# A change to a kernel

A Trainium2 kernel in raw Bass. Each change is traced through the code before it is run; then its result is given, and at the end why.

## The inputs

From the reference program:

~~~python
D_MODEL = 1024
BATCH = 1
SEQ = 256
DEPTH = 2
CHUNK = 64
Q_BLOCK = 128
MEM_LEN = 256
GMLP_BLOCK = 128
A_GROUPS = 4
A_CH = 128
A_WIDTH = A_GROUPS * A_CH
B_HEADS = 4
B_HEAD_DIM = 128
B_WIDTH = B_HEADS * B_HEAD_DIM
C_HEADS = 4
C_QK_DIM = 64
C_V_DIM = 2 * C_QK_DIM
C_WIDTH = C_HEADS * C_V_DIM
D_GROUPS = 8
D_WIDTH = 512
CONV_W = 3
EVEN_IN = 2 * A_WIDTH + 3 * B_WIDTH + B_HEADS
ODD_IN = 2 * (2 * C_HEADS * C_QK_DIM) + C_WIDTH + 3 * D_WIDTH
EVEN_MIX = A_WIDTH + B_WIDTH
ODD_MIX = C_WIDTH + D_WIDTH
M_HEADS = 4
M_HEAD_DIM = D_MODEL // M_HEADS
D_FF = 2816
N_EXPERTS = 8
TOP_K = 2
D_FF_EXPERT = 3584
REL_BUCKETS = 32
REL_MAX_DIST = 128
EPS = 1e-6
N_EVEN = (DEPTH + 1) // 2
N_ODD = DEPTH // 2
HEAD_DIM = 128
RET_HEADS = D_MODEL // (2 * HEAD_DIM)
RET_DK = HEAD_DIM
RET_DV = HEAD_DIM
HGRN_HEADS = D_MODEL // (2 * HEAD_DIM)
HGRN_DK = HEAD_DIM
HGRN_DV = HEAD_DIM
RET_WIDTH = RET_HEADS * RET_DV
HGRN_WIDTH = HGRN_HEADS * HGRN_DV
RET_QK_W = RET_HEADS * RET_DK
def setup_inputs(seed=0):
    out = dict(first_inputs(seed))
    for name, value in second_inputs(seed + 1).items():
        if name != "x":
            out[name + "_2"] = value
    return out
def setup_inputs(seed=0):
    import zlib
    import numpy as np
    out = dict(_drawn_inputs(seed))
    spreads = {}
    factors = {'norm_mem_q': 3.057,
     'norm_mem_kv': 3.335,
     'diff_lambda_q1': 5.048,
     'ret_norm_w_2': 8.0,
     'hgrn_norm_w_2': 8.0,
     'hgrn_lb_logits_2': 8.0,
     'norm1_w_2': 5.809,
     'norm2_w_2': 6.62,
     'ada_b_2': 3.301,
     'conv_b_2': 34.26,
     'final_norm_w_2': 7.366}
    for name, (base, spread) in spreads.items():
        noise = np.random.default_rng([zlib.crc32(name.encode()), seed]).standard_normal(out[name].shape)
        drawn = base * np.exp(spread * noise) if base else spread * noise
        out[name] = __import__('jax').numpy.asarray(drawn.astype(out[name].dtype))
    for name, factor in factors.items():
        out[name] = (out[name] * factor).astype(out[name].dtype)
    return out
~~~

## The kernel

This version passes the check below. Parts that the changes do not touch are left out, as marked.

~~~python
from contextlib import ExitStack
import math
import numpy as np
import concourse.bass as bass
from concourse import mybir
ACT = mybir.ActivationFunctionType
ALU = mybir.AluOpType
F32 = mybir.dt.float32
F32R = mybir.dt.float32r
I32 = mybir.dt.int32
AX = mybir.AxisListType
P = 128
D = 1024
KB = D // P
S = 256
NT = S // P
CHUNK = 64
H = 4
EPS = 1e-6
D_FF = 2816
FB = D_FF // P
NE = 8
FE = 3584
FBE = FE // P
CAP = 128
PASSES = -(-S // CAP)
# ... lines 27 to 32 stand in the diff
LN_SPLIT = 2.0 ** 63
# ... lines 34 to 54 left out
def unit_table():
# ... lines 56 to 67 left out
    def ffn(i, gate, up, dn, l):
# ... lines 69 to 87 left out
    before = len(units)
# ... lines 89 to 150 left out
        self.at = {}
        self.turn = {}
    def plan(self, key, n, banks=range(8)):
        for i in range(n):
            b = banks[self.turn.get(banks, 0) % len(banks)]
            self.turn[banks] = self.turn.get(banks, 0) + 1
            self.at[key, i] = (b, self.uses[b])
            self.uses[b] += 1
    def bank(self, key, i=0):
        return self.at[key, i][0]
    def wait_free(self, eng, key, i=0):
        b, n = self.at[key, i]
        if n:
            eng.wait_ge(self.free[b], n)
    def wait_full(self, eng, key, i=0):
        b, n = self.at[key, i]
        eng.wait_ge(self.full[b], n + 1)
    def wait_drained(self, eng, key, i=0):
        b, n = self.at[key, i]
        eng.wait_ge(self.free[b], n + 1)
    def filled(self, ins, key, i=0):
        ins.then_inc(self.full[self.at[key, i][0]], 1)
    def drained(self, ins, key, i=0):
        ins.then_inc(self.free[self.at[key, i][0]], 1)
def build(nc, w, out):
    ctx = ExitStack()
    with ctx:
# ... lines 178 to 190 left out
        xT = sb("xT", [P, KB, S])
# ... lines 192 to 195 left out
        Z, Z_r = sb_both("Z", [P, 11 * 1024])
        flog = sb("flog", [H, S])
        sg = sb("sg", [P, 2, S])
# ... lines 199 to 201 left out
        modc = sb("modc", [P, 96])
        tiny = sb("tiny", [P, 256])
        cnt_i = sb("cnt_i", [P, 1], I32)
        line = sb("line", [H, SPAN])
        bank = [ctx.enter_context(nc.psum_tensor(f"bank{i}", [P, 512], F32)) for i in range(8)]
# ... lines 207 to 210 left out
        def col(name, i, n=1):
            o = COLS[name][0] + i
            return cols[:, o:o + n]
# ... lines 214 to 217 left out
        def zs(i, n=1):
            return Z[:, i * 1024:(i + n) * 1024]
        def fm(ap, nb=4):
            return ap.rearrange("p (b s) -> p b s", b=nb)
        tcur = [0]
        def tny(n):
            a = tiny[:, tcur[0]:tcur[0] + n]
            tcur[0] += n
            return a
# ... lines 227 to 233 left out
        gA = tny(8)
# ... lines 235 to 241 left out
        den = tny(2)
        early_root = tny(1)
# ... lines 244 to 249 stand in the diff
        w_full = [sem(f"w_full{i}") for i in range(MSLOT)]
# ... lines 251 to 267 left out
        PER = dict(sq=8, sqa=1, rc=1, hrc=1, xn=8, xh=8, xl=0, mh=8, ml=8, fa=1, fb=1, fc=1, wf=1, wfh=1, vsq=1, vss=1, vrm=1, vn=1, ya=4, ws0=1,
# ... lines 269 to 275 stand in the diff
            inst -= sum(i < inst for i in ABSENT.get(name, ()))
            eng.wait_ge(sems[name], PER[name] * inst + k)
        SPLIT = {k: i for i, k in enumerate(("f", "f.out", "m0.q", "m0.out", "ffn0", "o", "o.out", "m1.q", "m1.out", "b0",
                                             "b0.out", "ffn1", "b1", "b1.out", "ffn2"))}
        low_base, n = {}, 0
        for key in SPLIT:
# ... lines 282 to 310 left out
        quarters, first_quarter, release, wu_count = [], {}, [], 0
        for nm, j in units:
# ... lines 313 to 315 left out
            last_down = nm.endswith(".d") and j == FB // 4
            for q in range(2 if last_down else 4):
# ... lines 318 to 323 stand in the diff
                    release.append((nm, 2 * j + 1))
                elif nm.endswith(".gu") or nm.endswith(".d") or nm in TOKEN_MAJOR:
                    wu_count += 1
                    release.append(("wu", wu_count))
# ... lines 328 to 334 stand in the diff
        for k, n in (("f.q", 4), ("f.f", 1), ("f.k", 4), ("line", 1), ("f.S", 4), ("nrm1", 1), ("f.v", 2), ("f.u", 2), ("spread1", 1), ("f.u2", 2),
                     ("f.vv", 2), ("f.pT", 4), ("f.gm", 4), ("f.pv", 4), ("f.res", 8)):
# ... lines 337 to 339 left out
        def plan_mem(l, i):
            for k, n in ((f"m{l}.k", 4), (f"nrm{i}", 1), (f"m{l}.k4", 4), (f"spread{i}", 1),
                         (f"m{l}.q", 8), (f"m{l}.S", 4), (f"m{l}.v", 4),
                         (f"m{l}.pT", 4), (f"m{l}.pv", 4), (f"m{l}.res", 8)):
# ... lines 344 to 360 stand in the diff
        for k, n in (("rl", 1), ("nrm6", 1), ("hm", 4), ("rp", 1)):
            G.plan(k, n)
        for k in ("nrm8", "turn8", "spread8"):
# ... lines 364 to 370 stand in the diff
                G.plan(f"b{l}.lv{lv}", 2, LO)
            for k, n in ((f"b{l}.lvx", 1), (f"b{l}.rpv", 2), (f"b{l}.hpv", 2), (f"b{l}.res", 4)):
                G.plan(k, n, LO)
            for k, n in ((f"b{l}.rv", 2), (f"b{l}.rg", 4), (f"b{l}.hg", 2), (f"hn{1 + 2 * l}", 1), (f"b{l}.hg2", 1),
                         (f"hb{1 + 2 * l}", 2), (f"b{l}.hg3", 1), (f"hn{2 + 2 * l}", 1), (f"hb{2 + 2 * l}", 2),
                         (f"b{l}.res4", 4)):
                G.plan(k, n, HI)
            for n in range(2):
# ... lines 379 to 385 stand in the diff
        xnf = xn[:, :, :].rearrange("p b s -> p (b s)")
        mhf = mhat[:, :, :].rearrange("p b s -> p (b s)")
        h_raw = Z[:, FB * S:2 * FB * S].rearrange("p (f s) -> p f s", f=FB)
        h_hi = Z_r[:, 0:FB * S].rearrange("p (f s) -> p f s", f=FB)
        h_lo = Z_r[:, FB * S:2 * FB * S].rearrange("p (f s) -> p f s", f=FB)
# ... lines 391 to 396 stand in the diff
        HE_hi, HE_lo = (Z_r[:, at + i * FBE * CAP:at + (i + 1) * FBE * CAP] for i in range(2))
# ... lines 398 to 426 left out
                eng.wait_ge(sems["wu"], n)
# ... lines 428 to 438 left out
        def gcol(i):
            return {0: lambda kb: col("norm_mix", kb), 1: lambda kb: ones[:, 0:1], 2: lambda kb: col("norm_mem_q", kb),
                    3: lambda kb: col("norm_ffn", kb), 4: lambda kb: col("norm_mix", 8 + kb),
                    5: lambda kb: col("norm_mem_q", 8 + kb), 6: lambda kb: col("norm_ffn", 8 + kb),
                    8: lambda kb: gain78[:, kb:kb + 1], 12: lambda kb: col("final2", kb)}.get(
                i, lambda kb: gA[:, kb:kb + 1])
# ... lines 445 to 536 left out
        def _(pe):
# ... lines 538 to 541 left out
            def weights(nm, j, q):
                Q = first_quarter[nm, j] + q
                pe.wait_ge(sems["wlo"], Q + 1)
                return wh(Q), raw(Q, ring_r)
            def used(mm, nm, j, q):
                key, n = release[first_quarter[nm, j] + q]
                if key == "wu":
                    mm.then_inc(sems["wu"], 1)
            def block_products(dst, hi, lo, x_hi, x_lo, have_hi, have_lo, order=range(KB)):
# ... lines 551 to 555 left out
                for n, kb in enumerate(order):
# ... lines 557 to 563 stand in the diff
                    for n in range(2):
                        hi, lo = ws[n]
# ... lines 566 to 576 stand in the diff
            def split_ready(inst):
# ... lines 578 to 592 stand in the diff
                    hi, lo = weights(nm, j, m)
                    G.wait_free(pe, key, i)
                    have_hi, have_lo = have if m == 0 else (ready, ready)
                    G.filled(block_products(bank[G.bank(key, i)][:, 0:S], hi, lo, x_hi, x_lo, have_hi, have_lo, order),
                             key, i)
            def proj_in_two(nm, key, have, order, between):
                have_hi, have_lo = have
                for half in range(2):
                    for m in range(4):
# ... lines 602 to 605 left out
                        dst = bank[G.bank(key, m)][:, 0:S]
# ... lines 607 to 618 left out
            def proj_t(nm, j, x_hi=xh, x_lo=xl, between=None):
                for q in range(4):
# ... lines 621 to 623 left out
                    for k in range(2):
                        kb = 2 * q + k
                        c = slice(k * 512, (k + 1) * 512)
                        for t in range(NT):
# ... lines 628 to 630 left out
                            dst = bank[G.bank(nm, 2 * j + t)][:, :]
# ... lines 632 to 635 left out
            def keep_busy(key, n):
                for _ in range(n):
                    pe.matmul(bank[G.bank(key)][:, 0:S], ident, const[:, 0:S], start=True, stop=True)
# ... lines 639 to 646 stand in the diff
                        W(pe, "sq", i, kb + 1)
                    for t in range(NT):
                        mm = pe.matmul(bank[G.bank(key)][:, t:t + 1], sqb(i, kb)[:, t * P:(t + 1) * P], ones[:, 0:1],
                                       start=(n == 0 and t == 0), stop=(kb == KB - 1), skip_group_check=True)
                G.filled(mm, key)
# ... lines 652 to 667 stand in the diff
            def head_norm_sums(i, sq):
# ... lines 669 to 695 left out
            def pv(i, h, v):
# ... lines 697 to 699 left out
                for kt in range(2):
                    mm = pe.matmul(bank[G.bank(key, h)][:, 0:S], v(kt), pT[:, h, kt, :],
# ... lines 702 to 719 stand in the diff
                            if g == 0:
# ... lines 721 to 725 left out
                def out_products(d, f, hi, lo):
                    dst = bank[G.bank(key, d // 2)][:, (d % 2) * S:(d % 2 + 1) * S]
# ... lines 728 to 753 left out
            dst = bank[G.bank("f.f")][:, 0:S]
# ... lines 755 to 803 left out
            def mem_attention(l, ni, smi, pvi):
# ... lines 805 to 841 left out
                have = (lambda kb: W(pe, "xh", SPLIT[f"m{l}.out"], kb + 1),
                        lambda kb: G.wait_drained(pe, f"m{l}.pv", kb // 2))
                for j in range(2):
# ... lines 845 to 852 stand in the diff
                G.wait_free(pe, "o.bm", h)
# ... lines 854 to 1011 left out
            for g in range(4):
                if g % 2 == 0:
                    pe.wait_ge(M1["ylo"], 2 * NE + 1 + g // 2)
                for k in range(2):
                    d = 2 * g + k
                    dst = bank[LAST_BANK[g]][:, k * S:(k + 1) * S]
# ... lines 1018 to 1040 left out
            G.filled(mm, "spread8")
# ... lines 1042 to 1051 stand in the diff
                for i in range(4):
# ... lines 1053 to 1134 left out
        def _(act):
            at = [0]
            def prep(n=1):
                for Q in range(at[0], at[0] + n):
                    nm, j, q = quarters[Q]
                    if Q < 2:
                        act.wait_ge(first_in[Q], 16)
                    elif q == 0 or Q == 2:
                        wait_unit(act, unit_no[nm, j])
                    if Q_MOE <= Q < Q_MOE + 4:
                        act.wait_ge(M1["used"], 4 * NU * NE)
                    elif Q >= 4:
                        wait_quarter_used(act, Q - 4)
                    act.activation(wh(Q), raw(Q), ACT.Copy).then_inc(sems["whi"], 1)
                at[0] += n
            def squares(i, src=xT, kbs=range(KB)):
                for kb in kbs:
                    wait_src(act, i, kb)
                    act.activation(sqb(i, kb), src[:, kb, :], ACT.Square).then_inc(sems["sq"], 1)
            def root(i):
                key = f"nrm{i}"
# ... lines 1156 to 1161 stand in the diff
                sqrt_table()
                squares(i)
                root(i)
            def split_x(i, base=None, kbs=range(KB)):
                for kb in kbs:
# ... lines 1167 to 1171 left out
                    ins.then_inc(sems["xh"], 1)
# ... lines 1173 to 1175 left out
                    act.activation(XH[:, b0 + b, :], fm(src)[:, b, :], ACT.Copy).then_inc(sems["xh"], 1)
# ... lines 1177 to 1180 left out
            def evac(key, i, dst, func=ACT.Copy, scale=1.0, width=S, off=0):
                G.wait_full(act, key, i)
                G.drained(act.activation(dst, bank[G.bank(key, i)][:, off:off + width], func, scale=scale), key, i)
# ... lines 1184 to 1224 left out
            act.activation(f2, f2, ACT.Ln, bias=1.0).then_inc(sems["fb"], 1)
# ... lines 1226 to 1249 left out
                act.activation(XH[:, 4 + h, :], bank[G.bank("f.pv", h)][:, 0:S], ACT.Copy).then_inc(sems["xh"], 1)
# ... lines 1251 to 1253 left out
            act.activation(lbc[:, 0:8], lbc[:, 0:8], ACT.Exp).then_inc(sems["lb2"], 1)
# ... lines 1255 to 1257 left out
            def mem_attention(l, ni, smi, pvi):
# ... lines 1259 to 1279 left out
                for h in range(H):
                    G.wait_full(act, f"m{l}.pv", h)
                    act.activation(XH[:, 2 * h:2 * h + 2, :].rearrange("p a b -> p (a b)"),
                                   bank[G.bank(f"m{l}.pv", h)][:, :], ACT.Copy).then_inc(sems["xh"], 2)
# ... lines 1284 to 1297 stand in the diff
                    G.wait_drained(act, f"ffn{i}.gu{fb // 2}", fb % 2)
                    act.activation(h_hi[:, fb, :], h_raw[:, fb, :], ACT.Copy).then_inc(sems["hh"], 1)
                def gated(fb):
                    W(act, "cv1", l, fb + 1)
                    if fb >= 2:
                        G.wait_drained(act, f"ffn{i}.gu{fb // 2 - 1}", fb % 2)
                    act.activation(sg[:, fb % 2, :], cv[:, fb % 2, :], ACT.Silu).then_inc(sems["cv2"], 1)
# ... lines 1305 to 1322 stand in the diff
                        if fb:
# ... lines 1324 to 1332 left out
            act.wait_ge(c_in, 16)
# ... lines 1334 to 1347 stand in the diff
                exps(2, True, [h])
# ... lines 1349 to 1383 left out
                .then_inc(sems["rt"], 1)
# ... lines 1385 to 1430 left out
            for l in range(2):
                if l == 0:
# ... lines 1433 to 1436 left out
                    G.drained(act.activation(sums8[:, :], bank[G.bank("nrm8")][0:2, 0:S], ACT.Copy), "nrm8")
# ... lines 1438 to 1450 stand in the diff
                act.activation(T10, z, ACT.Exp, scale=-1.0).then_inc(sems["z0"], 1)
                link(act, act.activation(T9, z, ACT.Abs), "ac")
                link(act, act.activation(T9, T9, ACT.Exp, scale=-1.0), "ac")
                act.activation(zs(8), z, ACT.Sigmoid, scale=-1.0).then_inc(sems["kk"], 1)
# ... lines 1455 to 1498 left out
        def _(dve):
            def dlink(ins):
                link(dve, ins, "dc")
            at = [0]
            waiting = [(l, j, m) for nm, j in units if nm.startswith("ada") for l in [int(nm[3])] for m in range(4)]
            def modulation():
                l, j, m = waiting.pop(0)
# ... lines 1506 to 1511 left out
                ins = dve.scalar_tensor_tensor(out=prod, in0=prod, scalar=1.0, in1=c_act[:, :], op0=ALU.mult, op1=ALU.mult,
                                               accum_out=modc[:, o:o + 1])
# ... lines 1514 to 1519 stand in the diff
            def low(n=1, rows=True):
                for Q in range(at[0], at[0] + n):
                    nm, j, q = quarters[Q]
                    dve.wait_ge(sems["whi"], Q + 1)
                    dve.tensor_tensor(raw(Q, ring_r), raw(Q), wh(Q).bitcast(F32), ALU.subtract).then_inc(sems["wlo"], 1)
                    if rows and waiting and unit_no[f"ada{waiting[0][0]}", waiting[0][1]] < unit_no[nm, j]:
                        modulation()
                at[0] += n
            def add_squares(i, kbs):
                for kb in kbs:
                    W(dve, "sq", i, kb + 1)
                    ins = dve.tensor_tensor(sqb(i, 0), sqb(i, 0), sqb(i, kb), ALU.add)
# ... lines 1532 to 1534 left out
                        dlink(ins)
# ... lines 1536 to 1541 stand in the diff
                g = gcol(i)
                for kb in range(KB):
                    dve.scalar_tensor_tensor(out=dst[:, kb, :], in0=src[:, kb, :], scalar=g(kb),
                                             in1=bank[G.bank(key)][:, 0:S], op0=ALU.mult, op1=ALU.mult)\
                        .then_inc(sems["xn"], 1)
                W(dve, "xn", i, KB)
                if not hold:
                    G.drained(dve.memset(tiny[:, 255:256], 0.0), key)
            def norm(i, src=xT, dst=xn):
                norm_column(i)
                norm_apply(i, src, dst)
            def x_low(inst, base=None):
                for kb in range(KB):
                    W(dve, "xh", SPLIT[inst], kb + 1)
                    hi = XH[:, kb, :].bitcast(F32)
                    if base is None:
                        ins = dve.tensor_tensor(xn_r[:, kb, :], xn[:, kb, :], hi, ALU.subtract)
# ... lines 1559 to 1562 left out
                    ins.then_inc(sems["xl"], 1)
# ... lines 1564 to 1567 left out
                        .then_inc(sems["xl"], 1)
# ... lines 1569 to 1574 left out
            def evac(key, i, dst, width=S):
                G.wait_full(dve, key, i)
                G.drained(dve.tensor_copy(dst, bank[G.bank(key, i)][:, 0:width]), key, i)
# ... lines 1578 to 1685 left out
            dve.tensor_tensor(lbc[:, 4:8], l1, lbc[:, 8:12], ALU.subtract).then_inc(sems["lb1"], 1)
# ... lines 1687 to 1709 left out
            def mem_attention(l, ni, smi, pvi):
# ... lines 1711 to 1728 left out
                for h in range(H):
                    W(dve, "xh", SPLIT[f"m{l}.out"], 2 * h + 2)
                    G.drained(dve.tensor_tensor(xn_r[:, 2 * h:2 * h + 2, :].rearrange("p a b -> p (a b)"),
                                                bank[G.bank(f"m{l}.pv", h)][:, :],
                                                XH[:, 2 * h:2 * h + 2, :].rearrange("p a b -> p (a b)").bitcast(F32),
# ... lines 1734 to 1739 stand in the diff
                        add_squares(3 + 3 * l, [m - 1] if m == 5 else [5, 6])
                    if m < 4 or (l == 0 and m < 7):
                        low(rows=m < 4)
                    if l == 1:
# ... lines 1744 to 1753 stand in the diff
                    key, f = f"ffn{i}.gu{fb // 2}", fb % 2
                    if i == 0:
# ... lines 1756 to 1763 stand in the diff
                        .then_inc(sems["hl"], 1)
                for fb in range(FB):
                    f = fb % 2
                    low()
                    if i == 0:
                        hidden(fb)
                        low()
# ... lines 1771 to 1777 stand in the diff
                        in1=cv[:, f, 1:S], op0=ALU.mult, op1=ALU.add))
                    dve.scalar_tensor_tensor(
                        out=cv[:, f, 2:S], in0=a[:, 0:S - 2], scalar=col("conv_w2", 3 * l * FB + fb),
                        in1=cv[:, f, 2:S], op0=ALU.mult, op1=ALU.add).then_inc(sems["cv1"], 1)
# ... lines 1782 to 1786 left out
                if i:
                    hidden(FB - 1)
                    hidden_low(FB - 2)
# ... lines 1790 to 1795 stand in the diff
                    b = bank[G.bank(key, g)]
                    if gate is None:
                        ins = dve.tensor_tensor(xT[:, 2 * g:2 * g + 2, :], b[:, :].rearrange("p (a s) -> p a s", a=2),
                                                xT[:, 2 * g:2 * g + 2, :], ALU.add)
                    else:
                        for k in range(2):
                            m = 2 * g + k
                            ins = dve.scalar_tensor_tensor(out=xT[:, m, :], in0=b[:, k * S:(k + 1) * S],
                                                           scalar=modc[:, gate + m:gate + m + 1], in1=xT[:, m, :],
                                                           op0=ALU.mult, op1=ALU.add)
# ... lines 1806 to 1815 stand in the diff
            modulation_done(0)
# ... lines 1817 to 1819 left out
            for h in range(H):
                G.wait_full(dve, "o.bm", h)
                b = bank[G.bank("o.bm", h)]
                dve.tensor_tensor(BM[:, h, 0, 0:P], b[:, P:S], cst("chunk_mask")[:, P:2 * P], ALU.add)
                G.drained(dve.tensor_tensor(BM[:, h, 1, :], b[:, 0:S], cst("chunk_mask"), ALU.add), "o.bm", h)
# ... lines 1825 to 1896 left out
            dlink(dve.tensor_tensor(gA, gA, col("norm1", 0, 8), ALU.mult))
# ... lines 1898 to 1921 left out
            dve.memset(tiny[:, 255:256], 0.0).then_inc(sems["r2"], 1)
            sel2, comb2 = selr.rearrange("p t e -> p (t e)"), comb.rearrange("p t e -> p (t e)")
            dve.tensor_scalar(sel2, sel2, 2.0, None, ALU.is_lt).then_inc(sems["r1"], 1)
# ... lines 1925 to 2028 left out
            dve.tensor_scalar(m8, m8, 1.0 / D, EPS, ALU.mult, ALU.add).then_inc(sems["mp"], 1)
# ... lines 2030 to 2032 left out
            def final_rows(kbs):
                for kb in kbs:
                    ins = dve.scalar_tensor_tensor(out=xT[:, kb, :], in0=xT[:, kb, :], scalar=col("norm_final", kb),
                                                   in1=bank[G.bank("spread8")][:, S:2 * S], op0=ALU.mult, op1=ALU.mult)
                    if kb == KB - 1:
                        G.drained(ins, "spread8")
            dve.wait_ge(swap_in, 16)
            dve.wait_ge(lmask_in, 16)
            for l in range(2):
                o = 48 * l
                if l == 0:
                    norm_apply(8, hold=True)
                    x_low("b0", 0)
                    for n in range(4):
                        low(1)
# ... lines 2048 to 2056 stand in the diff
                cosb = swp(LATE, "cos")
                sinb = swp(LATE, "sin")
# ... lines 2059 to 2065 left out
                dve.memset(tiny[:, 255:256], 0.0).then_inc(sems["z1"], 1)
# ... lines 2067 to 2071 left out
                dve.memset(tiny[:, 255:256], 0.0).then_inc(sems["kq"], 1)
# ... lines 2073 to 2198 left out
                dlink(dve.tensor_scalar(gA, modc[:, o + 32:o + 40], 1.0, None, ALU.add))
# ... lines 2200 to 2214 stand in the diff
    def put(name, rows):
# ... lines 2216 to 2252 left out
def expert_stream(inputs):
    gate, up, dn = (np.asarray(inputs["moe_w_" + n])[0] for n in ("gate", "up", "down"))
    gu = np.stack([a.reshape(NE, KB, P, FE // 256, 256) for a in (gate, up)], 4)
    gu = gu.transpose(0, 3, 2, 1, 4, 5).reshape(NE, FE // 256, P, 4096)
# ... lines 2257 to 2284 left out
~~~

## The check

Each version is built for the chip and then run in the instruction-level simulator with its race detector on. The run must end, and the outputs must be finite and agree with the reference within bounds. A version can fail by a data race, a semaphore race, a deadlock, NaN or inf, wrong values, a read of memory that it has not written, or a refusal by the build. The simulator fills memory that was never written with NaN and refuses most reads of bytes that still belong to an earlier tile. The race detector takes semaphore waits and drains, with what follows from them, as order. Queue order serves between TensorE's matmuls and transposes, except in the row-tile case below; on another engine it does not order a compute instruction's write after an earlier compute instruction's read, whatever the distance. It also counts as data races, when nothing orders them, two engines on one PSUM bank and 32-partition quadrant, reads included; two matmuls from different row tiles of one tiling mode into one bank and quadrant; and two Pool instructions in which different Q7 cores both read or both write the same 16 partitions, the cores being counted from each operand's start partition. A wait on an engine's compute instruction covers its earlier compute instructions. Most reads of SBUF or PSUM bytes last written under another tensor's name are refused, padding included.

## Change 1, to the kernel above

~~~diff
--- before.py
+++ after.py
@@ -27,6 +27,9 @@
 NSLOT = 6
 MSLOT = NSLOT + 1
 NADA = 12
+UW = S + 4
+PLAIN = {3: 0, 4: 1, 9: 2, 10: 3, 11: 4}
+SHIFT = {9: 24, 10: 48, 11: 72}
 LAM_INIT = 0.8 - 0.6 * math.exp(-0.3)
 NEG = -1e30
 SPAN = S + P
@@ -244,6 +247,7 @@
         both = tny(16).rearrange("p (kb i) -> p kb i", i=2)
         gain78 = tny(8)
         quad, root78 = tny(4), tny(2)
+        shifts = tny(4)
         psum_full = [sem(f"psum_full{i}") for i in range(8)]
         psum_free = [sem(f"psum_free{i}") for i in range(8)]
         G = Groups(psum_full, psum_free)
@@ -269,7 +273,7 @@
                    smax=4, sexp=4, p=4, pc=4, hsq=4, y=4, rgs=1, lam1=1, lam2=1, act0=1,
                    sg=FB, cv0=FB, cv1=FB, cv2=FB, adar=NADA, hh=FB, hl=FB, sgz=1,
                    yd=4, z0=1, z1=1, z2=1, kk=1, rot=2, dd=8, ee=8, xx=8,
-                   wu=0, whi=0, wlo=0, mp=1, mq=1, lb1=1, lb2=1, r1=1, r2=1, rt=1, kq=1, dc=0, ac=0)
+                   uh=8, ul=8, fr=1, rr=1, wu=0, whi=0, wlo=0, mp=1, mq=1, lb1=1, lb2=1, r1=1, r2=1, rt=1, kq=1, dc=0, ac=0)
         sems = {k: sem("s_" + k) for k in PER}
         ABSENT = {"sq": (7,), "sqa": (7, 8), "rc": (7,), "xn": (7,)}
         def W(eng, name, inst, k=1):
@@ -318,6 +322,8 @@
                 quarters.append((nm, j, q))
                 if last_down:
                     release.append((f"{nm[:4]}.res", 3))
+                elif nm in ("ffn1.gu", "ffn2.gu") and j == 0 and q == 0:
+                    release.append((f"{nm[:4]}.g0", 0))
                 elif nm.endswith(".gu") and q % 2:
                     release.append((f"{nm}{j}", q // 2))
                 elif nm in TOKEN_MAJOR and q == 3:
@@ -328,7 +334,6 @@
                 else:
                     release.append((psum_key(nm), 4 * j + q))
         Q_MOE = first_quarter[units[U_MOE]]
-        EXPOSED = (3, 4, 9, 10, 11)
         LO, HI = range(0, 4), range(4, 8)
         G.plan("nrm0", 1)
         G.plan("spread0", 1)
@@ -344,17 +349,26 @@
                 G.plan(k, n)
             for n in range(4):
                 G.at[f"m{l}.k", 4 + n] = G.at[f"m{l}.k4", n]
-        def plan_ffn(i, ni):
-            G.plan(f"nrm{ni}", 1)
-            G.plan(f"spread{ni}", 1)
-            for j in range(FB // 2):
+        def plan_ffn(i, ni, res):
+            if i:
+                G.plan(f"ffn{i}.g0", 1, (G.bank(res, 0),))
+            first = G.bank(res, 1 if i else 0)
+            G.plan(f"ffn{i}.gu0", 1, (first,))
+            G.plan(f"nrm{ni}", 1, (G.bank(res, 4),))
+            G.plan(f"spread{ni}", 1, (G.bank(res, 5),))
+            G.turn[LO] = first + 1
+            G.plan(f"ffn{i}.gu0b", 1, LO)
+            G.at[f"ffn{i}.gu0", 1] = G.at[f"ffn{i}.gu0b", 0]
+            for j in range(1, FB // 2):
                 G.plan(f"ffn{i}.gu{j}", 2, LO)
             G.plan(f"ffn{i}.res", 4, HI)
         plan_mem(0, 2)
-        plan_ffn(0, 3)
-        G.plan("nrm4", 1)
-        G.plan("spread4", 1)
-        for k, n in (("o.q", 4), ("o.k", 4), ("o.bm", 4), ("o.SA", 4), ("o.v", 2), ("o.SB", 4), ("o.h", 4),
+        plan_ffn(0, 3, "m0.res")
+        G.plan("o.q", 4, LO)
+        G.plan("nrm4", 1, (4,))
+        G.plan("spread4", 1, (5,))
+        G.turn[range(8)] = 0
+        for k, n in (("o.k", 4), ("o.bm", 4), ("o.SA", 4), ("o.v", 2), ("o.SB", 4), ("o.h", 4),
                      ("o.gb", 4), ("o.gc", 4), ("o.pT", 4), ("o.pv", 4), ("hn0", 1), ("hb0", 2), ("o.res", 8)):
             G.plan(k, n)
         plan_mem(1, 5)
@@ -364,7 +378,16 @@
             G.plan(k, 1)
         LAST_BANK = (4, 5, 6, 7)
         for l in range(2):
-            for k, n in ((("nrm10", 1), ("spread10", 1)) if l else ()) + ((f"b{l}.hf", 4), (f"b{l}.hq", 4), (f"b{l}.rq", 4), (f"b{l}.rk", 4),
+            if l:
+                G.plan("b1.hf", 4, LO)
+                G.plan("nrm10", 1, (4,))
+                G.plan("spread10", 1, (5,))
+                G.plan("b1.hq", 4, (6, 7, 4, 0))
+                G.turn[range(8)] = 1
+            else:
+                G.plan("b0.hf", 4)
+                G.plan("b0.hq", 4)
+            for k, n in ((f"b{l}.rq", 4), (f"b{l}.rk", 4),
                          (f"b{l}.rot", 4), (f"b{l}.hi", 2), (f"b{l}.rS", 4)):
                 G.plan(k, n)
             for lv in range(8):
@@ -379,7 +402,7 @@
                 G.at[f"b{l}.hg", 2 + n] = G.at[f"b{l}.hg{2 + n}", 0]
             for n in range(4):
                 G.at[f"b{l}.res", 4 + n] = G.at[f"b{l}.res4", n]
-            plan_ffn(l + 1, 9 + 2 * l)
+            plan_ffn(l + 1, 9 + 2 * l, f"b{l}.res")
         G.plan("nrm12", 1)
         G.plan("spread12", 1)
         xnb = lambda kb: xn[:, kb, :]
@@ -391,6 +414,9 @@
         mn_hi = Z_r[:, 0:2048].rearrange("p (kb s) -> p kb s", kb=KB)
         mn_lo = swap_r[:, :].rearrange("p (kb s) -> p kb s", kb=KB)
         wf_hi, wf_lo = Z_r[:, 0:1024], Z_r[:, 1024:2048]
+        plain_hi, plain_lo = (Z_r[:, i * KB * UW:(i + 1) * KB * UW].rearrange("p (kb s) -> p kb s", kb=KB) for i in range(2))
+        roots = Z[:, 17 * S:18 * S]
+        first_rows = Z[:, 18 * S:20 * S].rearrange("p (g s) -> p g s", g=2)
         hm = zs(0, 2).rearrange("p (t d) -> p t d", t=2)
         xg = fm(zs(4, 2), KB)
         at = 2048
@@ -557,7 +583,7 @@
                     have_lo(kb)
                     mm = pe.matmul(dst, hi[:, kb * P:(kb + 1) * P], x_lo(kb), start=False, stop=(n == KB - 1))
                 return mm
-            def two_blocks(dsts, ws, x_hi, x_lo, have_hi, have_lo, one_bank=False):
+            def two_blocks(dsts, ws, x_hi, x_lo, have_hi, have_lo, one_bank=False, within=None):
                 for kb in range(KB):
                     a = slice(kb * P, (kb + 1) * P)
                     have_hi(kb)
@@ -566,11 +592,23 @@
                         pe.matmul(dsts[n], hi[:, a], x_hi(kb), start=(kb == 0 and not (one_bank and n)), stop=False,
                                   skip_group_check=one_bank)
                         pe.matmul(dsts[n], lo[:, a], x_hi(kb), start=False, stop=False, skip_group_check=one_bank)
+                    if within:
+                        within(kb)
                 for kb in range(KB):
                     have_lo(kb)
                     done = [pe.matmul(dsts[n], ws[n][0][:, kb * P:(kb + 1) * P], x_lo(kb), start=False, stop=(kb == KB - 1),
                                       skip_group_check=one_bank) for n in range(2)]
                 return done
+            def plain_blocks(i, dsts, ws, one_bank=False):
+                n, width = PLAIN[i], S + 2 if i in SHIFT else S
+                def norm_between(kb):
+                    if kb == 4:
+                        norm_sums(i)
+                    elif kb == KB - 1:
+                        norm_spread(i)
+                return two_blocks([d[:, 0:width] if width > S else d for d in dsts], ws,
+                                  lambda kb: plain_hi[:, kb, 0:width], lambda kb: plain_lo[:, kb, 0:width],
+                                  lambda kb: W(pe, "uh", n, kb + 1), lambda kb: W(pe, "ul", n, kb + 1), one_bank, norm_between)
             ready = lambda kb: None
             xh = lambda kb: XH[:, kb, :]
             xl = lambda kb: xn_r[:, kb, :]
@@ -578,15 +616,19 @@
                 n, order = SPLIT[inst], (4, 5, 6, 7, 0, 1, 2, 3) if inst == "o.out" else range(KB)
                 return (lambda kb: W(pe, "xh", n, order.index(kb) + 1),
                         lambda kb: W(pe, "xl", 0, low_base[inst] + order.index(kb) + 1))
-            def proj_f(nm, j, key, x_hi=xh, x_lo=xl, have=(ready, ready), order=range(KB), between=None, paired=False):
-                if paired:
-                    ws = [weights(nm, j, m) for m in range(2)]
+            def proj_f(nm, j, key, x_hi=xh, x_lo=xl, have=(ready, ready), order=range(KB), between=None, paired=False, plain=None):
+                for p in range(0, 4 if plain else 2 if paired else 0, 2):
+                    ws = [weights(nm, j, p + m) for m in range(2)]
                     for m in range(2):
-                        G.wait_free(pe, key, 4 * j + m)
-                    done = two_blocks([bank[G.bank(key, 4 * j + m)][:, 0:S] for m in range(2)], ws, x_hi, x_lo, *have)
+                        G.wait_free(pe, key, 4 * j + p + m)
+                    dsts = [bank[G.bank(key, 4 * j + p + m)] for m in range(2)]
+                    if plain and p == 0:
+                        done = plain_blocks(plain, [d[:, 0:S + 2] if plain in SHIFT else d[:, 0:S] for d in dsts], ws)
+                    else:
+                        done = two_blocks([d[:, 0:S] for d in dsts], ws, x_hi, x_lo, *have)
                     for m in range(2):
-                        G.filled(done[m], key, 4 * j + m)
-                for m in range(2 if paired else 0, 4):
+                        G.filled(done[m], key, 4 * j + p + m)
+                for m in range(4 if plain else 2 if paired else 0, 4):
                     if between:
                         between(m)
                     i = 4 * j + m
@@ -639,8 +681,6 @@
             def norm_sums(i):
                 key, first = f"nrm{i}", KB - direct(i)
                 G.wait_free(pe, key)
-                if i in EXPOSED:
-                    keep_busy(key, 2)
                 W(pe, "sqa", i)
                 for n, kb in enumerate([0] + list(range(first, KB))):
                     if n:
@@ -652,16 +692,11 @@
             def norm_spread(i):
                 key = f"spread{i}"
                 G.wait_free(pe, key)
-                if i in EXPOSED:
-                    keep_busy(key, 1)
                 W(pe, "rc", i)
                 for t in range(NT):
                     mm = pe.matmul(bank[G.bank(key)][:, t * P:(t + 1) * P], rcol[:, i % 2, t:t + 1].to_broadcast([P, P]),
                                    ident, start=True, stop=True)
                 G.filled(mm, key)
-                if i in EXPOSED:
-                    G.wait_drained(pe, f"nrm{i}")
-                    keep_busy(f"nrm{i}", 2)
             def norm(i):
                 norm_sums(i)
                 norm_spread(i)
@@ -702,18 +737,25 @@
                                    start=(kt == 0), stop=(kt == 1))
                 G.filled(mm, key, h)
             def ffn(i, ni, inst):
-                norm(ni)
                 have_hi, have_lo = split_ready(inst)
                 for j in range(FB // 2):
                     key = f"ffn{i}.gu{j}"
                     for f in range(2):
-                        if j == 0 and f == 0:
-                            ws = [weights(f"ffn{i}.gu", 0, g) for g in range(2)]
-                            G.wait_free(pe, key, 0)
-                            done = two_blocks([bank[G.bank(key, 0)][:, g * S:(g + 1) * S] for g in range(2)], ws, xh, xl,
-                                              have_hi, have_lo, one_bank=True)
-                            used(done[0], f"ffn{i}.gu", 0, 0)
-                            G.filled(done[1], key, 0)
+                        if j == 0:
+                            ws = [weights(f"ffn{i}.gu", 0, 2 * f + g) for g in range(2)]
+                            G.wait_free(pe, key, f)
+                            dst = bank[G.bank(key, f)]
+                            if f == 0 and i:
+                                G.wait_free(pe, f"ffn{i}.g0")
+                                done = plain_blocks(ni, [bank[G.bank(f"ffn{i}.g0")][:, 0:S + 2], dst[:, 0:S + 2]], ws)
+                                G.filled(done[0], f"ffn{i}.g0")
+                            elif f == 0:
+                                done = plain_blocks(ni, [dst[:, g * S:(g + 1) * S] for g in range(2)], ws, one_bank=True)
+                            else:
+                                done = two_blocks([dst[:, g * S:(g + 1) * S] for g in range(2)], ws, xh, xl,
+                                                  have_hi, have_lo, one_bank=True)
+                            used(done[0], f"ffn{i}.gu", 0, 2 * f)
+                            G.filled(done[1], key, f)
                             continue
                         for g in range(2):
                             hi, lo = weights(f"ffn{i}.gu", j, 2 * f + g)
@@ -845,8 +887,7 @@
                     proj_f(f"m{l}.out", j, f"m{l}.res", have=have if j == 0 else (ready, ready))
             mem_attention(0, 2, 1, 1)
             ffn(0, 3, "ffn0")
-            norm(4)
-            proj_f("o.q", 0, "o.q", have=split_ready("o"), paired=True)
+            proj_f("o.q", 0, "o.q", have=split_ready("o"), plain=4)
             proj_f("o.k", 0, "o.k")
             pe.wait_ge(tile_in, 16)
             for h in range(H):
@@ -1042,10 +1083,8 @@
             keep_busy("nrm8", 2)
             pe.wait_ge(swap_in, 16)
             for l in range(2):
-                if l:
-                    norm(10)
                 rq, rk, rv, hq, kk, hi = fm(zs(0)), fm(zs(1)), zs(2), fm(zs(4)), fm(zs(8)), zs(6)
-                proj_f(f"b{l}.hf", 0, f"b{l}.hf", have=split_ready(f"b{l}"), paired=True)
+                proj_f(f"b{l}.hf", 0, f"b{l}.hf", have=split_ready(f"b{l}"), paired=True, plain=10 if l else None)
                 proj_f(f"b{l}.hq", 0, f"b{l}.hq")
                 proj_f(f"b{l}.rq", 0, f"b{l}.rq")
                 proj_f(f"b{l}.rk", 0, f"b{l}.rk")
@@ -1156,6 +1195,14 @@
                 G.wait_full(act, key)
                 G.drained(act.activation(rcol[:, i % 2, :], bank[G.bank(key)][:, 0:NT], ACT.Sqrt, scale=1.0 / D, bias=eps),
                           key)
+            def plain_high(i, kb):
+                if kb == 0 and i in SHIFT:
+                    act.activation(plain_hi[:, :, S:S + 2], modc[:, SHIFT[i]:SHIFT[i] + KB].unsqueeze(2).to_broadcast([P, KB, 2]),
+                                   ACT.Copy)
+                act.activation(plain_hi[:, kb, 0:S], xT[:, kb, :], ACT.Copy, scale=gcol(i)(kb)).then_inc(sems["uh"], 1)
+            def root_rows(i):
+                G.wait_full(act, f"spread{i}")
+                act.activation(roots, bank[G.bank(f"spread{i}")][:, 0:S], ACT.Copy).then_inc(sems["rr"], 1)
             def sqrt_table():
                 link(act, act.activation(early_root, eps, ACT.Sqrt), "ac")
             def norm(i):
@@ -1284,14 +1331,15 @@
                 prep(4)
             def ffn(i, ni, base=None):
                 sqrt_table()
-                squares(ni, kbs=range(0, 4))
-                for kb in range(4, 7):
-                    prep()
+                for kb in range(KB):
+                    if 4 <= kb < 7:
+                        prep()
                     squares(ni, kbs=[kb])
-                squares(ni, kbs=[7])
+                    plain_high(ni, kb)
+                prep()
                 root(ni)
+                root_rows(ni)
                 split_x(ni, base)
-                prep()
                 l = i - 1
                 cv = mhf[:, 0:512].rearrange("p (b s) -> p b s", b=2)
                 def hidden_high(fb):
@@ -1305,18 +1353,23 @@
                 for fb in range(FB):
                     key, f = f"ffn{i}.gu{fb // 2}", fb % 2
                     prep()
-                    G.wait_full(act, key, f)
+                    if fb:
+                        G.wait_full(act, key, f)
+                        gate = bank[G.bank(key, f)][:, 0:S]
+                    else:
+                        W(act, "fr", i)
+                        gate = first_rows[:, 0, :]
                     if i == 0:
                         if fb >= 2:
                             G.wait_drained(act, f"ffn{i}.gu{fb // 2 - 1}", f)
-                        act.activation(sg[:, f, :], bank[G.bank(key, f)][:, 0:S], ACT.Silu).then_inc(sems["sg"], 1)
+                        act.activation(sg[:, f, :], gate, ACT.Silu).then_inc(sems["sg"], 1)
                         prep()
                         if fb:
                             hidden_high(fb - 1)
                     else:
                         if fb >= 2:
                             W(act, "cv2", l, fb - 1)
-                        act.activation(cv[:, f, :], bank[G.bank(key, f)][:, 0:S], ACT.Identity,
+                        act.activation(cv[:, f, :], gate, ACT.Identity,
                                        scale=col("conv_w2", (3 * l + 2) * FB + fb),
                                        bias=col("conv_b2", l * FB + fb)).then_inc(sems["cv0"], 1)
                         prep()
@@ -1334,14 +1387,18 @@
             act.activation(c_act[:, :], c_act[:, :], ACT.Silu).then_inc(sems["act0"], 1)
             mem_attention(0, 2, 1, 1)
             ffn(0, 3)
-            squares(4)
+            for kb in range(KB):
+                squares(4, kbs=[kb])
+                plain_high(4, kb)
             act.wait_ge(line_out, 16)
             act.dma_start(tileR, bass.AP(line_dram, 0, [[1, P], [SPAN, H], [1, S]])).then_inc(tile_in, 16)
             root(4)
+            root_rows(4)
             split_x(4)
             prep(2)
             for h in range(4):
-                evac("o.q", h, fm(zs(0))[:, h, :], scale=float(CHUNK) ** -0.5)
+                if h >= 2:
+                    evac("o.q", h, fm(zs(0))[:, h, :], scale=float(CHUNK) ** -0.5)
                 prep()
             prep(4)
             for h in range(H):
@@ -1438,13 +1495,17 @@
                     W(act, "mp", 0)
                     act.activation(quad, quad, ACT.Sqrt).then_inc(sems["mq"], 1)
                 else:
-                    squares(10)
+                    for kb in range(KB):
+                        squares(10, kbs=[kb])
+                        plain_high(10, kb)
                     root(10)
+                    root_rows(10)
                 split_x(8 + 2 * l, 48 * l)
                 prep(2)
                 z, E, T9, T10 = zs(5), zs(3), zs(9), zs(10)
                 for m in range(4):
-                    evac(f"b{l}.hf", m, z[:, m * S:(m + 1) * S])
+                    if l == 0 or m >= 2:
+                        evac(f"b{l}.hf", m, z[:, m * S:(m + 1) * S])
                     prep()
                 for m in range(4):
                     G.wait_drained(act, f"b{l}.hf", m)
@@ -1514,6 +1575,7 @@
                 if m == 3:
                     ins.then_inc(sems["adar"], 1)
             def modulation_done(l):
+                assert not [w for w in waiting if w[0] == l]
                 W(dve, "adar", l, NADA)
                 mods = modc[:, 48 * l:48 * l + 48]
                 dlink(dve.tensor_tensor(mods, mods, col("ada_b", 48 * l, 48), ALU.add))
@@ -1536,6 +1598,19 @@
             def norm_column(i):
                 G.wait_drained(dve, f"nrm{i}")
                 dve.reciprocal(rcol[:, i % 2, :], rcol[:, i % 2, :]).then_inc(sems["rc"], 1)
+            def plain_low(i, kb):
+                W(dve, "uh", PLAIN[i], kb + 1)
+                if kb == 0 and i in SHIFT:
+                    dve.tensor_tensor(plain_lo[:, :, S:S + 2],
+                                      modc[:, SHIFT[i]:SHIFT[i] + KB].unsqueeze(2).to_broadcast([P, KB, 2]),
+                                      plain_hi[:, :, S:S + 2].bitcast(F32), ALU.subtract)
+                dve.scalar_tensor_tensor(out=plain_lo[:, kb, 0:S], in0=xT[:, kb, :], scalar=gcol(i)(kb),
+                                         in1=plain_hi[:, kb, 0:S].bitcast(F32), op0=ALU.mult, op1=ALU.subtract)\
+                    .then_inc(sems["ul"], 1)
+            def scaled(dst, i, key, n, off=0, scale=1.0):
+                W(dve, "rr", PLAIN[i])
+                return dve.scalar_tensor_tensor(out=dst, in0=bank[G.bank(key, n)][:, off:off + S], scalar=scale,
+                                                in1=roots, op0=ALU.mult, op1=ALU.mult)
             def norm_apply(i, src=xT, dst=xn, hold=False):
                 key = f"spread{i}"
                 G.wait_full(dve, key)
@@ -1734,6 +1809,8 @@
                                                 ALU.subtract), f"m{l}.pv", h)
                 for m in range(8):
                     residual(f"m{l}.res", blocks=[m])
+                    if l == 0 and m:
+                        plain_low(3, m - 1)
                     if m == 4:
                         add_squares(3 + 3 * l, range(1, 4))
                     elif m in (5, 6):
@@ -1744,10 +1821,28 @@
                         W(dve, "xn", 5, KB)
                         G.wait_drained(dve, f"m{l}.res", m)
                         dve.tensor_scalar(xg[:, m, :], xT[:, m, :], gcol(6)(m), None, ALU.mult).then_inc(sems["xn"], 1)
+                if l == 0:
+                    plain_low(3, KB - 1)
             def ffn(i, ni, inst, base=None, gate=None):
-                norm(ni)
+                low(rows=False)
+                norm_column(ni)
+                norm_apply(ni, hold=True)
+                first = bank[G.bank(f"ffn{i}.gu0", 0)]
+                if i:
+                    gates = bank[G.bank(f"ffn{i}.g0")]
+                    G.wait_full(dve, f"ffn{i}.g0")
+                    dve.tensor_copy(shifts[:, 0:1], gates[:, S:S + 1])
+                    G.drained(scaled(first_rows[:, 0, :], ni, f"ffn{i}.g0", 0), f"ffn{i}.g0")
+                    G.wait_drained(dve, f"ffn{i}.g0")
+                    dve.tensor_scalar(first_rows[:, 0, :], first_rows[:, 0, :], shifts[:, 0:1], None, ALU.add)\
+                        .then_inc(sems["fr"], 1)
+                    G.wait_full(dve, f"ffn{i}.gu0", 0)
+                    dve.tensor_copy(shifts[:, 1:2], first[:, S:S + 1])
+                else:
+                    G.wait_full(dve, "ffn0.gu0", 0)
+                    scaled(first_rows[:, 0, :], ni, "ffn0.gu0", 0).then_inc(sems["fr"], 1)
+                G.drained(scaled(first_rows[:, 1, :], ni, f"ffn{i}.gu0", 0, 0 if i else S), f"spread{ni}")
                 x_low(inst, base)
-                low(rows=False)
                 l = i - 1
                 cv = mhf[:, 0:512].rearrange("p (b s) -> p b s", b=2)
                 def hidden(fb):
@@ -1756,8 +1851,13 @@
                         W(dve, "sg", 0, fb + 1)
                     else:
                         W(dve, "cv2", l, fb + 1)
-                    G.drained(dve.tensor_tensor(h_raw[:, fb, :], bank[G.bank(key, f)][:, S:2 * S], sg[:, f, :],
-                                                ALU.mult), key, f)
+                    if fb == 0 and i:
+                        ins = dve.scalar_tensor_tensor(out=h_raw[:, fb, :], in0=first_rows[:, 1, :], scalar=shifts[:, 1:2],
+                                                       in1=sg[:, f, :], op0=ALU.add, op1=ALU.mult)
+                    else:
+                        up = bank[G.bank(key, f)][:, S:2 * S] if fb else first_rows[:, 1, :]
+                        ins = dve.tensor_tensor(h_raw[:, fb, :], up, sg[:, f, :], ALU.mult)
+                    G.drained(ins, key, f)
                 def hidden_low(fb):
                     W(dve, "hh", i, fb + 1)
                     dve.tensor_tensor(h_lo[:, fb, :], h_raw[:, fb, :], h_hi[:, fb, :].bitcast(F32), ALU.subtract)\
@@ -1771,7 +1871,7 @@
                         if fb:
                             hidden_low(fb - 1)
                         continue
-                    a = bank[G.bank(f"ffn{i}.gu{fb // 2}", f)]
+                    a = bank[G.bank(f"ffn{i}.gu{fb // 2}", f)] if fb else first_rows[:, 0, :]
                     W(dve, "cv0", l, fb + 1)
                     dlink(dve.scalar_tensor_tensor(
                         out=cv[:, f, 1:S], in0=a[:, 0:S - 1], scalar=col("conv_w2", (3 * l + 1) * FB + fb),
@@ -1790,6 +1890,10 @@
                 hidden_low(FB - 1)
                 low(16)
                 low(4 if i < 2 else 2, rows=False)
+                if i == 1:
+                    modulation_done(1)
+                    dlink(dve.tensor_scalar(gA, modc[:, 56:64], 1.0, None, ALU.add))
+                    dlink(dve.tensor_tensor(gA, gA, col("norm1", 8, 8), ALU.mult))
                 for g in range(4):
                     key = f"ffn{i}.res"
                     G.wait_full(dve, key, g)
@@ -1806,10 +1910,23 @@
                     G.drained(ins, key, g)
                     if g:
                         add_squares(4 if i == 0 else 8 + 2 * i, ((), (1,), (2, 3), (4, 5))[g])
+                        if i < 2:
+                            for kb in (2 * g - 2, 2 * g - 1):
+                                plain_low(4 + 6 * i, kb)
+                if i < 2:
+                    for kb in (6, 7):
+                        plain_low(4 + 6 * i, kb)
             mem_attention(0, 2, 1, 1)
             ffn(0, 3, "ffn0")
-            norm(4)
+            norm_column(4)
+            norm_apply(4, hold=True)
+            for h in range(2):
+                G.wait_full(dve, "o.q", h)
+            for h in range(2):
+                G.drained(scaled(fm(zs(0))[:, h, :], 4, "o.q", h, scale=float(CHUNK) ** -0.5), "o.q", h)
             x_low("o")
+            G.wait_drained(dve, "o.q", 1)
+            G.drained(dve.memset(tiny[:, 255:256], 0.0), "spread4")
             low(2, rows=False)
             dve.memset(BM[:, :, 0, P:S], NEG)
             low(4)
@@ -2048,9 +2165,20 @@
                         final_rows(range(2 * n, 2 * n + 2))
                     low(2)
                 else:
-                    dlink(dve.tensor_scalar(gA, modc[:, o + 8:o + 16], 1.0, None, ALU.add))
-                    dlink(dve.tensor_tensor(gA, gA, col("norm1", 8 * l, 8), ALU.mult))
-                    norm(10)
+                    norm_column(10)
+                    norm_apply(10, hold=True)
+                    zf = fm(zs(5))
+                    for m in range(2):
+                        G.wait_full(dve, "b1.hf", m)
+                        dve.tensor_copy(shifts[:, 2 + m:3 + m], bank[G.bank("b1.hf", m)][:, S:S + 1])
+                        ins = scaled(zf[:, m, :], 10, "b1.hf", m)
+                        if m:
+                            G.drained(ins, "spread10")
+                        else:
+                            dlink(ins)
+                    G.wait_drained(dve, "spread10")
+                    for m in range(2):
+                        G.drained(dve.tensor_scalar(zf[:, m, :], zf[:, m, :], shifts[:, 2 + m:3 + m], None, ALU.add), "b1.hf", m)
                     x_low("b1", o)
                     low(6)
                 z, E, T9, T10, kk, hq = zs(5), zs(3), zs(9), zs(10), zs(8), zs(4)
@@ -2200,15 +2328,16 @@
                 dlink(dve.tensor_tensor(gA, gA, col("norm2", 8 * l, 8), ALU.mult))
                 for m in range(8):
                     residual(f"b{l}.res", o + 16, [m])
+                    if m:
+                        plain_low(9 + 2 * l, m - 1)
                     if m == 4:
                         add_squares(9 + 2 * l, range(1, 4))
                     elif m in (5, 6):
                         add_squares(9 + 2 * l, [m - 1] if m == 5 else [5, 6])
                     if m < 7:
                         low()
+                plain_low(9 + 2 * l, KB - 1)
                 ffn(l + 1, 9 + 2 * l, f"ffn{l + 1}", o + 24, o + 40)
-                if l == 0:
-                    modulation_done(1)
             norm(12)
 def columns(inputs):
     table = np.zeros((P, NCOLS), np.float32)
~~~

### Trace

1. The diff, hunk by hunk.
 - Constants: `UW = 260`, `PLAIN` numbers norms 3, 4, 9, 10, 11 as 0 to 4, and `SHIFT` gives modc columns 24, 48, 72.
 - `shifts = tny(4)`; semaphores `uh`, `ul` (8 per use), `fr`, `rr` (1 per use).
 - `release`: quarter 0 of ffn1.gu and ffn2.gu goes to `ffn{i}.g0`.
 - Bank plans for ffn, o and b1 are rewritten; nrm and spread get single fixed banks.
 - New views of Z: `plain_hi`, `plain_lo`, `roots`, `first_rows`.
 - PE: `two_blocks` takes `within`; `plain_blocks`; `proj_f` takes `plain`; the keep_busy calls for exposed norms are removed; ffn, o.q and b1.hf start on un-normed x.
 - ACT: `plain_high`, `root_rows`, one prep moved ahead of root, and first-block evacuations removed.
 - DVE: `plain_low`, `scaled`, held spreads, `first_rows`, and `modulation_done(1)` moved earlier.

2. Z ranges in fp32 columns. `plain_hi` is 0 to 2080, `plain_lo` 2080 to 4160, `roots` 4352 to 4608, `first_rows` 4608 to 5120. `h_hi` is 0 to 5632 and `h_raw` starts at 5632. Do the plain writes for norms 4 and 10 hit `h_hi` while the down products read it? `last_down` gives unit 5 two quarters, blocks 20 and 21, and both are released at res 3. Their columns are 5120 to 5632, outside the new buffers. Whether the earlier blocks are finished before res 0 is full rests on left-out lines; the release table suggests it.

3. Widths. `plain_blocks` writes 258 columns per destination when i is in SHIFT. Each of those has its own bank of 512 columns. For i=3 the two 256-column halves share one bank and the second has no start. At kb==4, `norm_sums` starts a group in another bank, (res, 4). No accumulation bits are lost.

4. Semaphore counts. `W(pe, "uh", n, kb + 1)` waits for 8n+kb+1, and ACT adds 8 per norm in the order 3, 4, 9, 10, 11. `rr` waits for n+1; `fr` waits for i+1 with i = 0, 1, 2. All match. The SHIFT columns are written by ACT and DVE before the kb=0 increment, which covers them.

5. Does the moved prep deadlock? It stands before `root(ni)`, and PE's plain blocks need `rc`, hence root. In ffn0 the residual loop gives 7 lows and ffn 1, then 44 in the fb loop and 20 after. There are 66 quarters in ffn0, plus the 2 of o.q needed before the scaled read. So 4 gu quarters are ready when the fb loop starts, and the fourth is gu3. Its prep waits for quarter g0-1, the last of m0.out, which is full before the plain blocks. No cycle follows if ACT's count matches DVE's; the left-out preps are consistent with that.

6. Bank plan. With the printed plans, m0.res falls on banks 0 to 7. Then ffn0.gu0 takes bank 0, nrm3 bank 4, spread3 bank 5, gu0b bank 1, and gu1 banks 2 and 3. Planned order equals use order on each. For b1: hf is in LO, nrm10 in 4, spread10 in 5, hq in 6, 7, 4, 0, and rq from bank 1. Every reuse has its `wait_free`.

7. Who reads the spread bank, and in what order? PE fills it once in `norm_spread(3)`, at kb == 7 of the plain blocks. On ACT, after `root(ni)`:
 `G.wait_full(act, f"spread{i}")`
 `act.activation(roots, bank[G.bank(f"spread{i}")][:, 0:S], ACT.Copy).then_inc(sems["rr"], 1)`.
 On DVE, after `norm_column(ni)`:
 `G.wait_full(dve, key)`, then eight `scalar_tensor_tensor` with `in1=bank[G.bank(key)][:, 0:S]`.
 Both engines wait for the same value of `psum_full[5]` and then read bank 5, columns 0 to 256, all 128 partitions.

8. Is there any order between these two? In the direction ACT first, DVE waits for `rr` only inside `scaled`, which comes after the whole of `norm_apply`. The printed `norm_apply` goes from its wait_full straight to `g = gcol(i)`, with no wait on ACT. In the direction DVE first, ACT waits for `xn` at the earliest in `split_x`, which stands after `root_rows`. The `rc` increment and root's drain both precede the spread matmul. Nothing orders the two reads.

9. Could timing hide it? Both engines are released by the same increment. ACT has nothing left between root and `root_rows`, and DVE nothing between `norm_column` and `norm_apply`. The Trainium skill's PSUM page says that two engines on one bank and quadrant at once collide, ScalarE read with VectorE read included, raise an error and mostly return wrong data. The check counts reads as well. Before the change, only DVE read the spread bank of norm 3; ACT read nrm, a different bank. The pair repeats for norms 4, 9, 10 and 11.

10. Is `first_rows[:, 1, :]` safe in ffn0? DVE writes it in `scaled`, incrementing spread3's free semaphore, and reads it in `hidden(0)`. `hidden(0)` waits for `sg`, which follows `fr`, but `fr` was raised by the row 0 instruction just before. The intervening `x_low` waits for `xh`, and `low()` for `whi` of gu4, released by PE's `wu`; none of these follows row 1. The Trainium skill's VectorE page says the drain alone does not make such a read safe, though one intervening op removed the stale read in its measurement. `modulation` has left-out lines and may contain a wait. This is a possible second race. For i≥1 the `dlink` on the cv operations covers it.

11. In-place shift steps. For ffn1, row 0 is followed by `G.wait_drained(dve, f"ffn{i}.g0")` before the add. For b1, `G.wait_drained(dve, "spread10")` precedes the adds on z. Both cover the earlier `shifts` copies.

12. o.q writes Z 0 to 512 over `plain_hi`. Both full waits come first, and they follow PE's last plain read and, through `ul`, DVE's own reads. This is ordered.

13. gA and `modulation_done(1)`. The move lies past the same lows, so the assert sees the same list. ACT's gA reads for norm 9 were followed by `uh`, which DVE waited for, so rewriting gA is ordered.

14. Weighing. The ScalarE and VectorE reads of bank 5 in ffn0 are unordered on every schedule and come first in program order; the row 1 read comes later and is only possible. Arithmetic and counts otherwise agree. The forecast is a PSUM bank conflict between `root_rows` and `norm_apply`, reported as a data race.

Verdict before the run: it fails with a data race (chance of passing: 5 in 100).

### Result

The version failed with a data race.

~~~text
PsumBankConflict: PSUM bank conflict (core 0): Activation READ(bank5) and the earlier DVE READ(bank5) both use PSUM bank 5, partitions 0-31, and nothing orders them: the earlier instruction is DVE instruction #278 and engine Activation is only synchronized with DVE instructions through #270.
Prior Instruction I-19541 : DVE TensorScalarPtr out=[dt.float32@xn_set+1792:[[2048, 128], [1, 256]]] in=[dt.float32@xT_set+1792:[[2048, 128], [1, 256]], dt.float32@cols_set+55:[[753, 128], [1, 1]], dt.float32@bank5_set:[[512, 128], [1, 256]]] op0=AluOpType.mult reverse0=False op1=AluOpType.mult reverse1=False apply_transpose=False is_tensor_scalar_addr=False is_scalar_tensor_tensor=True is_tensor_tensor_scan=False negate_second_output=False  update:S[s_xn]++1
Current Instruction I-15723 : ACT Activation wait:S[psum_full5]>=12 out=[dt.float32@Z_set+4352:[[11264, 128], [1, 256]]] in=[dt.float32@bank5_set:[[512, 128], [1, 256]], 0, 1, 0] func=ActivationFunctionType.Copy  update:S[s_rr]++1
~~~

## Trying a fix

Step 8 found this: `root_rows` is the Activation READ(bank5), `norm_apply` DVE instruction #278, and synchronization ends at #270. Waiting for `xn` inside `root_rows` orders all five norms. Step 10's unwaited read of `first_rows[:, 1, :]` is mended too, by a wait on the spread's drained count.

~~~diff
--- before.py
+++ after.py
@@ -1202,4 +1202,5 @@
                 act.activation(plain_hi[:, kb, 0:S], xT[:, kb, :], ACT.Copy, scale=gcol(i)(kb)).then_inc(sems["uh"], 1)
             def root_rows(i):
+                W(act, "xn", i, KB)
                 G.wait_full(act, f"spread{i}")
                 act.activation(roots, bank[G.bank(f"spread{i}")][:, 0:S], ACT.Copy).then_inc(sems["rr"], 1)
@@ -1843,4 +1844,5 @@
                     scaled(first_rows[:, 0, :], ni, "ffn0.gu0", 0).then_inc(sems["fr"], 1)
                 G.drained(scaled(first_rows[:, 1, :], ni, f"ffn{i}.gu0", 0, 0 if i else S), f"spread{ni}")
+                G.wait_drained(dve, f"spread{ni}")
                 x_low(inst, base)
                 l = i - 1
~~~

ACT now reads the spread bank only after the eighth `xn` increment, and `scaled` still waits for `rr`, so both directions are closed. `norm_apply` waits for nothing that follows `root_rows`, so no cycle appears. The second wait counts DVE's own increment, after its only use of that count. The remaining risk is a fault hidden behind the first one: Z regions reused near left-out lines, or the quarter order of the moved `prep`. Chance of passing: 72 in 100.

The patched version passed the check.

The run confirms that the `xn` wait orders the two bank reads. The version was not run on a chip. The patch cures that fault: both engines still read the bank, but one after the other. It gives up the overlap of the `roots` copy with `norm_apply`, which was the fault itself. The `wait_drained` after row 1 was not tested alone, so neither its need nor a second race is proven.

## Why change 1 failed

The rule stands in the check's text: two engines on one PSUM bank and 32-partition quadrant need an order, reads included. Before the change a single reader, DVE, protected the spread bank of these norms.

A chip could be harmed too: the Trainium skill's PSUM page measures this pair of reads as an error with mostly wrong data. Both readers start on one increment, so overlap is likely (not run).

The trace in hindsight. Steps 7 and 8 decided it: one wait value for two readers, and `rr` awaited only after `norm_apply`. Recounted: 8 + 44 + 20 = 72 lows against 4 + 66 + 2 quarters; blocks 20 and 21 lie at columns 5120 to 5632; spread3 falls on bank 5, the bank that the message names. Steps 2, 5 and 6 leaned on left-out lines. Step 10's possible second race, row 1 of `first_rows` in ffn0, was not reported by the failing run, and the patched version waits there, so neither run confirms nor refutes it. The pass also bears out the counts and the early prep in the simulator.

To carry over. When a change adds a second engine as reader of a PSUM bank and quadrant, look for a semaphore that orders its read against the first engine's reads; a shared wait on the fill orders neither.
